# A change to a kernel

A Trainium2 kernel in raw Bass. Each change is traced through the code before it is run; then its result is given, and at the end why.

## The inputs

From the reference program:

~~~python
D_MODEL = 2048
BATCH = 1
SEQ = 1024
DEPTH = 1
CHUNK = 64
EPS = 1e-6
NEG_INF = -1e30
A_HEADS = 6
A_DK = 128
A_DV = 128
A_QF = A_HEADS * A_DK
A_WIDTH = A_HEADS * A_DV
B_HEADS = 5
B_DH = 128
B_WIDTH = B_HEADS * B_DH
B_PREV_CHUNKS = 8
B_BAND = B_PREV_CHUNKS + 1
REL_CLIP = 128
C_HEADS = 5
C_DK = 64
C_DV = 128
C_QK = C_HEADS * C_DK
C_WIDTH = C_HEADS * C_DV
ROPE_BASE = 10000.0
D_MIX = A_WIDTH + B_WIDTH + C_WIDTH
SPLIT_SIZES = (A_QF, A_QF, A_WIDTH, A_WIDTH,
               B_WIDTH, B_WIDTH, B_WIDTH, B_WIDTH,
               C_QK, C_QK, C_WIDTH, C_WIDTH)
D_IN = 2 * A_QF + 2 * A_WIDTH + 4 * B_WIDTH + 2 * C_QK + 2 * C_WIDTH
kernel_name = "hybrid_hgrn2_bandattn_retention"
_drawn_inputs = setup_inputs
def setup_inputs(seed: int = 0) -> dict:
    key = jax.random.key(seed)
    ks = jax.random.split(key, 8)
    x = jax.random.normal(ks[0], (BATCH, SEQ, D_MODEL), jnp.float32)
    w_in = jax.random.normal(ks[1], (DEPTH, D_MODEL, D_IN), jnp.float32) * D_MODEL ** -0.5
    norm_gain = 1.0 + 0.05 * jax.random.normal(ks[2], (DEPTH, D_MODEL), jnp.float32)
    lb_logits = 0.5 * jax.random.normal(ks[3], (DEPTH, A_QF), jnp.float32)
    hgrn_norm_gain = 1.0 + 0.05 * jax.random.normal(ks[4], (DEPTH, A_DV), jnp.float32)
    rel_bias = 0.1 * jax.random.normal(ks[5], (DEPTH, B_HEADS, 2 * REL_CLIP + 1), jnp.float32)
    w_out = jax.random.normal(ks[6], (DEPTH, D_MIX, D_MODEL), jnp.float32) * D_MIX ** -0.5
    final_gain = 1.0 + 0.05 * jax.random.normal(ks[7], (D_MODEL,), jnp.float32)
    return {"x": x, "w_in": w_in, "norm_gain": norm_gain, "lb_logits": lb_logits,
            "hgrn_norm_gain": hgrn_norm_gain, "rel_bias": rel_bias, "w_out": w_out,
            "final_gain": final_gain}
def setup_inputs(seed=0):
    import zlib
    import numpy as np
    out = dict(_drawn_inputs(seed))
    spreads = {}
    factors = {'hgrn_norm_gain': 3.414, 'rel_bias': 29.628}
    for name, (base, spread) in spreads.items():
        noise = np.random.default_rng([zlib.crc32(name.encode()), seed]).standard_normal(out[name].shape)
        drawn = base * np.exp(spread * noise) if base else spread * noise
        out[name] = __import__('jax').numpy.asarray(drawn.astype(out[name].dtype))
    for name, factor in factors.items():
        out[name] = (out[name] * factor).astype(out[name].dtype)
    return out
~~~

## The kernel

This version passes the check below. Parts that the changes do not touch are left out, as marked.

~~~python
from contextlib import ExitStack
import numpy as np
import concourse.bass as bass
from concourse import mybir
F32 = mybir.dt.float32
F32R = mybir.dt.float32r
I8 = mybir.dt.int8
ALU = mybir.AluOpType
ACT = mybir.ActivationFunctionType
AX_X = mybir.AxisListType.X
P = 128
D_MODEL, SEQ = 2048, 1024
# ... lines 13 to 15 left out
BLK = SEQ // P
HALF = 512
# ... lines 18 to 20 left out
A_HEADS, A_DK = 6, 128
# ... lines 22 to 59 left out
YSLOTS = 4
LEVELS = [64, 32, 16, 8, 4, 2, 1]
NL = len(LEVELS)
NM = NL - 1
# ... lines 64 to 70 stand in the diff
M0_C, M1_C = M0_B + B_HEADS * B_M0, M1_B + B_HEADS * B_M1
PARTS_C = A_HEADS * A_PARTS
M0_O = M0_C + C_HEADS * C_M0
def shape_tables():
# ... lines 75 to 80 left out
    start = np.ones((P, HALF), np.float32)
    start[:, ::P] = 0
    half = C_DK // 2
    freq = np.float32(10000.0) ** (-np.linspace(0.0, 1.0, half, dtype=np.float32))
    ang = np.arange(SEQ, dtype=np.float32)[:, None] * freq[None, :].astype(np.float32)
# ... lines 86 to 97 left out
def build(nc, xT, wi, w, wo, gain, lbl, hgain, relb, fgain, ident_d, level_d, start_d, rot_d, dec_d, outT):
    y_dram = nc.dram_tensor("y_scratch", (UNITS, P, SEQ), F32, kind="Internal").ap()
    z_dram = nc.dram_tensor("z_scratch", (TO, P, SEQ), F32, kind="Internal").ap()
    rel_dram = nc.dram_tensor("rel_scratch", (B_HEADS, BAND + P), F32, kind="Internal").ap()
    with ExitStack() as ctx:
        def sb(name, shape, dt=F32):
            return ctx.enter_context(nc.sbuf_tensor(name, shape, dt))
        def sem(name):
            return ctx.enter_context(nc.semaphore(name))
# ... lines 107 to 110 left out
        row = 4 * SEQ
        at = next_at()
        mv_hi = sb("mv_hi", [P, KB, SEQ], F32R)
        mv_lo = sb("mv_lo", [P, KB, SEQ], F32R)
        raws = over("raws", [P, RAWS, HALF], at + HK * row)
        sum_sq = [over(f"sum_sq{n}", [P, HALF], at + (HK + RAWS // 2) * row + n * row // 2) for n in range(2)]
        y_in = over("y_in", [P, YSLOTS, SEQ], at + (KB + HK) * row)
        acc_in = over("acc_in", [P, 2 * KB, SEQ], at)
# ... lines 119 to 123 left out
        arena = sb("arena", [P, 16, SEQ])
        in_hi = [over(f"in_hi{t}", [P, HK, HALF], arena_at + 8 * t * row, F32R) for t in range(2)]
        in_lo = [over(f"in_lo{t}", [P, HK, HALF], arena_at + (8 * t + 4) * row, F32R) for t in range(2)]
        x_first = over("x_first", [P, HK, HALF], arena_at + 8 * row)
        sq_first = over("sq_first", [P, HK, HALF], arena_at + 12 * row)
        rstd_at = next_at()
        rstd = sb("rstd", [P, SEQ])
# ... lines 131 to 133 left out
        part_hi = sb("part_hi", [P, HALF], F32R)
        part_lo = sb("part_lo", [P, HALF], F32R)
        stage = sb("stage", [P, SEQ])
        x_even = over("x_even", [P, SEQ], part_at)
        x_entry = [x_even, stage]
        in_raws = [over(f"in_raw{m}", [P, HALF], (at + 15 * row, at + 31 * row, rstd_at)[m // 2] + m % 2 * row // 2)
# ... lines 140 to 153 left out
        arena_r = over("arena_r", [P, 16, SEQ], arena_at, F32R)
        def arr(n):
            return arena[:, n, :]
        ones_f32 = stage[:, 0:P]
        def blocks(n):
            return arena[:, n, :].rearrange("p (c t) -> p c t", c=BLK)
        T2, GATE, VT, V, Y, ST, KDT, QE = range(8)
        K, LV1, LV0, B, T3, T1, Q, SC = range(8, 16)
# ... lines 162 to 173 left out
        def half(n):
            return slice(n * HALF, n * HALF + HALF)
# ... lines 176 to 195 left out
        prj = [ctx.enter_context(nc.psum_tensor(f"prj{n}", [P, SEQ], F32)) for n in range(2)]
        mix = [ctx.enter_context(nc.psum_tensor(f"mix{n}", [P, SEQ], F32)) for n in range(2)]
        def bank(s):
            return prj[(s // 2) % 2][:, half(s % 2)]
        def mixb(n):
            return mix[n][:, :].rearrange("p (c t) -> p c t", c=BLK)
# ... lines 202 to 232 left out
        filled = [sem("mix0_filled"), sem("mix1_filled")]
# ... lines 234 to 242 left out
        rstd_ready = sem("rstd_ready")
# ... lines 244 to 247 left out
        silu_sig = sem("silu_sig")
        silu_done = sem("silu_done")
# ... lines 250 to 258 left out
        k_ready = sem("k_ready")
# ... lines 260 to 266 left out
        qe_exp = sem("qe_exp")
        qe_ready = sem("qe_ready")
        kd_diff = sem("kd_diff")
        kd_exp = sem("kd_exp")
        kd_ready = sem("kd_ready")
        end_ready = sem("end_ready")
        state_ready = sem("state_ready")
# ... lines 274 to 280 stand in the diff
        y_stored = sem("y_stored")
        bias_in = sem("bias_in")
        bias_ready = sem("bias_ready")
# ... lines 284 to 410 left out
        def _(sp):
# ... lines 412 to 450 left out
            def store_tile(g):
                sp.wait_ge(tile_evicted, g - IN_TILES + 1)
                sp.dma_start(z_dram[g], stage[:]).then_inc(z_stored, 16)
# ... lines 454 to 541 left out
            sp.wait_ge(filled[1], M1_C + C_M1 * C_HEADS)
# ... lines 543 to 584 left out
        def _(pool):
# ... lines 586 to 588 left out
            nc.gpsimd.tensor_tensor(ones[:], ones_f32, ones_f32, ALU.mult).then_inc(ones_ready, 1)
# ... lines 590 to 605 left out
            for n in range(IN_GRANULES, W0 + 2 * OPEN):
                q, done = wslot(n), n - IN_GRANULES
                pool.wait_ge(w_in[q], 16 * (done // NG + 1))
                nc.gpsimd.tensor_scalar(w_hi[q][:], w_sum[q][:], 1.0, None, ALU.mult).then_inc(w_hi_done, 1)
# ... lines 610 to 620 left out
        def _(pe):
# ... lines 622 to 636 left out
            def project(g, stages):
# ... lines 638 to 642 left out
                for k in range(KB):
# ... lines 644 to 648 left out
                    for wt, mv in ((w_hi, mv_hi), (w_hi, mv_lo), (w_lo, mv_hi)):
                        for side in range(2):
                            last = nc.tensor.matmul(
                                prj[pair][:, half(side)], wt[wslot(q)][:, kk, :], mv[:, k, half(side)],
# ... lines 653 to 658 left out
            def fill(n, before):
                if not (isinstance(before, int) and before == 0):
                    pe.wait_ge(drained[n], before)
            def transposes(n, src, wait, value, before):
                pe.wait_ge(const_in, 112)
                pe.wait_ge(wait, value)
                fill(n, before)
                for c in range(BLK):
                    last = nc.tensor.transpose(mixb(n)[:, c, :], blocks(src)[:, c, :], ident[:])
                last.then_inc(filled[n], 1)
            def a_vtr(u):
                return transposes(0, VT, z2_in, 16 * (u + 1), A_M0 * u + 4)
            def part_sums(out, use):
# ... lines 672 to 689 stand in the diff
                    m = n % 2
                    pe.wait_ge(lv_ready, 2 * (NM * u + n + 1))
                    fill(m, (A_M0 * u + n // 2) if m == 0 else (A_M1 * u + 1 + n // 2))
                    size = LEVELS[n]
                    for c in range(BLK):
                        if n < WIDE:
                            for early in range(0, P, 2 * size):
                                late = early + size
                                out_row = early + size * (c % 2)
                                last = nc.tensor.matmul(
                                    mixb(m)[out_row:out_row + size, c, late:late + size],
                                    blocks(LV[n % 2])[:, c, early:early + size],
                                    blocks(LV[n % 2])[:, c, late:late + size], start=True, stop=True)
                        else:
                            for at in range(0, P, ROWS):
                                part = blocks(LV[n % 2])[:, c, at:at + ROWS]
                                last = nc.tensor.matmul(mixb(m)[at:at + ROWS, c, at:at + ROWS], part, part,
                                                        start=True, stop=True)
                    last.then_inc(filled[m], 1)
                return stage
            def a_kdtr(u):
                def stage():
                    transposes(1, T3, kd_ready, u + 1, A_M1 * u + 4)
                    a_vtr(u)
                return stage
            def a_state(u):
                def stage():
                    pe.wait_ge(drained[1], A_M1 * u + 5)
                    pe.wait_ge(drained[0], A_M0 * u + 5)
                    for c in range(BLK - 1):
                        last = nc.tensor.matmul(mixb(1)[:, c, :], blocks(KDT)[:, c, :],
                                                blocks(V)[:, c, :], start=True, stop=True)
                    last.then_inc(filled[1], 1)
                return stage
            def a_out(u):
                def stage():
                    pe.wait_ge(drained[1], A_M1 * u + 6)
                    pe.wait_ge(qe_ready, u + 1)
                    fill(0, A_M0 * u + 5)
                    for c in range(BLK):
                        last = nc.tensor.matmul(mixb(0)[:, c, :], blocks(V)[:, c, :],
                                                blocks(SC)[:, c, :], start=True, stop=(c == 0))
                        if c > 0:
                            last = nc.tensor.matmul(mixb(0)[:, c, :], blocks(ST)[:, c, :],
                                                    blocks(QE)[:, c, :], start=False, stop=True)
                    last.then_inc(filled[0], 1)
                return stage
            def sum_squares(n, use, half, before):
                def stage():
                    cols = slice(half * HALF, half * HALF + HALF)
                    if half == 0:
                        fill(n, before)
                    last = part_sums(mix[n][:, cols], use + half)
# ... lines 743 to 749 stand in the diff
                nk = max(2, min(p + 1, B_BAND))
                first, out_at = max(p, nk - 1) + 1 - nk, score_at(p)
                cuts = [0, nk * P] if nk < B_BAND else [0, 3 * P, nk * P]
                for lo, hi in zip(cuts, cuts[1:]):
                    keys = slice(first * P + lo, first * P + hi)
                    for wt, mv in ((BQH, BKH), (BQH, BK), (BQ, BKH)):
                        last = nc.tensor.matmul(
                            mix[0][:, out_at + lo:out_at + hi], arena_r[:, wt, p * P:p * P + P],
                            arena_r[:, mv, keys], start=(wt == BQH and mv == BKH), stop=(wt == BQ))
                last.then_inc(filled[0], 1)
            def b_ptr(i, p):
                pe.wait_ge(p_ready, BLK * i + p + 1)
                fill(1, M1_B + B_M1 * i + 2 * p)
                nk = min(p + 1, B_BAND)
                for j in range(nk):
                    last = nc.tensor.transpose(mixb(1)[:, j, :], blocks(BP[p % 2])[:, j, :], ident[:])
                last.then_inc(filled[1], 1)
            def b_pv(i, p):
                fill(1, M1_B + B_M1 * i + 2 * p + 1)
                nk = min(p + 1, B_BAND)
                for j in range(nk):
                    last = nc.tensor.matmul(mixb(1)[:, 5, :], blocks(V)[:, p + 1 - nk + j, :],
                                            blocks(BT[p % 2])[:, j, :], start=(j == 0),
                                            stop=(j == nk - 1))
                last.then_inc(filled[1], 1)
            def b_visit(i, n):
                def stage():
                    if n >= 2:
                        b_pv(i, n - 2)
                    if n < BLK:
                        b_scores(i, n)
                    if 1 <= n <= BLK:
                        b_ptr(i, n - 1)
                return stage
# ... lines 784 to 789 left out
            def c_scores(i):
                def stage():
                    pe.wait_ge(c_k, i + 1)
                    pe.wait_ge(c_rot, i + 1)
                    fill(1, M1_C + C_M1 * i + 1)
                    for c in range(BLK):
                        last = nc.tensor.matmul(mixb(1)[:, c, :], blocks(CK)[:, c, :],
                                                blocks(CQK)[:, c, :], start=True, stop=True)
                    last.then_inc(filled[1], 1)
                return stage
            def c_state(i):
                def stage():
                    pe.wait_ge(drained[1], M1_C + C_M1 * i + 1)
                    fill(0, M0_C + C_M0 * i + 1)
                    kt = arena[:, CKT, 0:BLK * C_DK].rearrange("p (c k) -> p c k", c=BLK)
                    for c in range(BLK - 1):
                        last = nc.tensor.matmul(mixb(0)[0:C_DK, c, :], kt[:, c, :],
                                                blocks(V)[:, c, :], start=True, stop=True)
                    last.then_inc(filled[0], 1)
                return stage
            def c_out(i):
                def stage():
                    pe.wait_ge(drained[0], M0_C + C_M0 * i + 2)
                    pe.wait_ge(c_qd, i + 1)
                    fill(1, M1_C + C_M1 * i + 2)
                    for c in range(BLK):
                        last = nc.tensor.matmul(mixb(1)[:, c, :], blocks(V)[:, c, :],
                                                blocks(CSC)[:, c, :], start=True, stop=(c == 0))
                        if c > 0:
                            last = nc.tensor.matmul(mixb(1)[:, c, :], blocks(CST)[:, c, :],
                                                    blocks(CQD)[:, c, :], start=False, stop=True)
                    last.then_inc(filled[1], 1)
                return stage
            def c_ss(i, half):
                return sum_squares(0, PARTS_C + 2 * i, half, M0_C + C_M0 * i + 2)
            def ones_product(n):
# ... lines 826 to 836 stand in the diff
            for st in range(OPEN, IN_STEPS):
                pe.wait_ge(in_acc_done, st - 3)
                for q in range(2):
# ... lines 840 to 845 left out
            def put(slot, *parts):
                before = stages[slot]
                def stage():
                    before()
                    for part in parts:
                        part()
# ... lines 852 to 859 stand in the diff
                put(b + 13, a_level(u, 4))
                put(b + 15, a_level(u, 5))
                put(b + 16, a_near(u))
                put(b + 17, a_kdtr(u))
                put(b + 18, a_state(u))
                put(b + 20, a_out(u))
                put(b + 22, a_ss(u, 0))
                put(b + 24 if u < A_HEADS - 1 else b + 23, a_ss(u, 1))
            for i in range(B_HEADS):
                b = B_FROM + B_EACH * i
                put(b, b_vtr(i))
                for n in range(BLK + 2):
                    put(b + 1 + n, b_visit(i, n))
            for i in range(C_HEADS - 1):
                b = C_AT[i]
                put(b, c_ktr(i), c_vtr(i))
                put(b + 1, c_scores(i))
                put(b + 2, c_state(i))
                put(b + 4, c_out(i))
                put(b + 5, c_ss(i, 0))
                put(b + 6, c_ss(i, 1))
            last_c = C_HEADS - 1
            for slot_at, part in ((223, c_ktr), (224, c_scores), (225, c_vtr), (227, c_state), (229, c_out)):
                put(slot_at, part(last_c))
            put(231, c_ss(last_c, 0))
# ... lines 885 to 910 left out
            def output_ss(n):
                pe.wait_ge(fsq_added, last_square[n] + 1)
                nc.tensor.matmul(mix[0][:, half(n)], ones[:].bitcast(F32), sum_sq[n][:], start=True,
# ... lines 914 to 922 left out
        def _(act):
# ... lines 924 to 934 left out
            def sigmoid_exp(m, at=T2):
                act.wait_ge(silu_clamped, m + 1)
                exp(arr(at), arr(at), scale=-1.0).then_inc(silu_exp, 1)
            def sigmoid_ln(m, at=T2):
                act.wait_ge(silu_exp, m + 1)
                ln(arr(at), arr(at), bias=1.0).then_inc(silu_log, 1)
            def sigmoid_inv(m, at=T2):
                act.wait_ge(silu_log, m + 1)
                exp(arr(at), arr(at), scale=-1.0).then_inc(silu_sig, 1)
            def sigmoid(m, at=T2):
                sigmoid_exp(m, at)
                sigmoid_ln(m, at)
                sigmoid_inv(m, at)
            def copy_v(fills):
                act.wait_ge(filled[0], fills)
                nc.scalar.activation(arr(V), mix[0][:], ACT.Copy).then_inc(drained[0], 1)
            def part_high(src):
                nc.scalar.activation(part_hi[:], src, ACT.Copy).then_inc(parts_hi, 1)
# ... lines 953 to 1010 left out
            def in_rms(n, nth):
                act.wait_ge(ss_ready, nth)
                inv_rms(mix[1][:, half(n)], mix[1][:, half(n)], D_MODEL, (rms_log, 1, nth)
                        ).then_inc(rstd_ready, 1)
# ... lines 1015 to 1025 left out
            def evict_until(slot):
                while pe_slot["next"] < DIRECT and 2 * NG * (pe_slot["next"] - IN_TILES + 1) <= slot:
# ... lines 1028 to 1032 left out
                    nc.scalar.activation(stage[:], prj[std_pair(g)][:], ACT.Copy).then_inc(tile_evicted, 1)
# ... lines 1034 to 1040 left out
            def a_z_second(u):
# ... lines 1042 to 1045 left out
                exp(arr(K), arr(T3), scale=-1.0).then_inc(z_sig, 1)
# ... lines 1047 to 1049 left out
            def qe_exp_of(u):
                act.wait_ge(b_ready, 2 * u + 2)
                exp(arr(QE), arr(B)).then_inc(qe_exp, 1)
                exp(end_dec[:, :], blocks(B)[:, :, P - 1]).then_inc(end_ready, 1)
# ... lines 1054 to 1070 left out
            for v in range(IN_STEPS):
# ... lines 1072 to 1082 left out
                if v == 6 * IN_PAIRS + 4:
                    act.wait_ge(w_used, 2 * 6 * IN_PAIRS)
                    load_z(0, K, z0_in)
# ... lines 1086 to 1096 left out
                    a_z_second(0)
                if v == 6 * IN_PAIRS + 9:
                    sigmoid(0, Q)
                if v == 6 * IN_PAIRS + 13:
# ... lines 1101 to 1108 stand in the diff
            load_z(2, VT, z2_in)
            qe_exp_of(0)
            h_high(13)
            def a_unit(u):
                b = A_FROM + A_EACH * u
                if u > 0:
                    a_z_first(u)
                    a_z_second(u)
                    sigmoid(2 * u, Q)
                    norm_first(0, A_M0 * u, 2 * u, u - 1)
# ... lines 1119 to 1136 stand in the diff
                evict_until(b + 6)
                for n in range(2, NM):
                    lv_exp_of(u, n)
# ... lines 1140 to 1144 left out
                exp(arr(LV0)[:, 0:HALF], arr(LV0)[:, 0:HALF]).then_inc(near_exp, 1)
                act.wait_ge(near_prod, 2 * u + 2)
                act.wait_ge(filled[1], A_M1 * u + 1)
                part_high(arr(LV0)[:, 0:HALF])
                load_z(4 * u + 4, K if u < A_HEADS - 1 else BQ, z0_in)
                if u == A_HEADS - 1:
                    load_z(TB + 1, BK, z3_in)
                act.wait_ge(silu_done, 2 * u + 2)
                load_z(4 * u + 5 if u < A_HEADS - 1 else TB + 3, T1, z1_in)
                evict_until(b + 13)
                act.wait_ge(filled[1], A_M1 * u + 5)
                nc.scalar.activation(arr(KDT), mix[1][:], ACT.Copy).then_inc(drained[1], 1)
                copy_v(A_M0 * u + 5)
                evict_until(b + 17)
                load_z(4 * u + 6, VT, z2_in)
            def norm_first(n_o, o_fills, gate, m):
                act.wait_ge(silu_done, gate)
                act.wait_ge(filled[n_o], o_fills)
                nc.scalar.activation(arr(T2), mix[n_o][:], ACT.Square).then_inc(osq_ready, 1)
                act.wait_ge(osq_ready, m + 1)
                part_high(arr(T2)[:, 0:HALF])
            def norm_second(first_used):
                act.wait_ge(first_part_used, first_used)
                part_high(arr(T2)[:, HALF:SEQ])
            def norm_ln(n_ss, ss_fills, stored):
                act.wait_ge(filled[n_ss], ss_fills)
                act.wait_ge(y_stored, stored)
                act.wait_ge(ones_ready, 2)
                ln(arr(Y), mix[n_ss][:], scale=1.0 / P, bias=eps_sb[:, 0:1]).then_inc(drained[n_ss], 1)
# ... lines 1174 to 1179 left out
                    nc.scalar.activation(arena_r[:, dst, :], arr(src), ACT.Copy).then_inc(bq_high, 1)
            for u in range(A_HEADS):
                a_unit(u)
# ... lines 1183 to 1189 stand in the diff
            def b_unit(i):
                if i > 0:
                    store_y(B0 + i - 1)
# ... lines 1193 to 1199 left out
                for n in range(BLK + 2):
# ... lines 1201 to 1216 left out
                    if 1 <= n <= BLK:
                        width = min(n, B_BAND) * P
                        act.wait_ge(filled[1], M1_B + B_M1 * i + 2 * n - 1)
                        nc.scalar.activation(arr(BT[(n - 1) % 2])[:, 0:width], mix[1][:, 0:width],
# ... lines 1221 to 1229 left out
                act.wait_ge(silu_done, 2 * A_HEADS + i + 1)
# ... lines 1231 to 1246 left out
            def c_unit(i):
# ... lines 1248 to 1253 left out
                else:
                    sigmoid(m)
                    act.wait_ge(filled[1], M1_C + C_M1 * i + 2)
# ... lines 1257 to 1266 left out
                norm_first(1, M1_C + C_M1 * i + 3, m + 1, A_HEADS + i)
                if not late:
                    scaled_k(i + 1)
# ... lines 1270 to 1276 stand in the diff
                if late:
                    store_y(UNITS - 2)
                    partner(i + 1)
# ... lines 1280 to 1293 left out
            act.wait_ge(filled[1], M1_C)
# ... lines 1295 to 1306 left out
            load_y(3)
            for n in range(4):
                first_hi(n)
# ... lines 1310 to 1316 stand in the diff
            norm_ln(0, M0_C + C_M0 * i + 3, 16 * UNITS)
            norm_exp(0, M0_C + C_M0 * i + 3)
            store_y(UNITS - 1)
            first_hi(HK - 1)
            def comb_high(idx):
                act.wait_ge(comb_sum, HK + idx + 1)
                if len(y_terms(idx)) == 2:
                    src = mix[0][:, half(idx % 2)]
# ... lines 1325 to 1341 left out
            def final_rms(n, done):
                act.wait_ge(fss_ready, done + 1)
                inv_rms(mix[0][:, half(n)], mix[0][:, half(n)], D_MODEL,
# ... lines 1345 to 1359 left out
        def _(dve):
# ... lines 1361 to 1365 left out
            def evict(g, dst):
                dve.wait_ge(w_used, std_used(g))
                return tt(arr(dst), prj[std_pair(g)][:], rstd[:], ALU.mult)
            def landed(t, dst, arrived, count):
# ... lines 1370 to 1372 left out
                return tt(arr(dst), arr(dst), rstd[:], ALU.mult)
            def silu_clamp(m, at=T2):
                ts(arr(at), arr(T1), -SAFE, None, ALU.max).then_inc(silu_clamped, 1)
# ... lines 1376 to 1379 left out
            def silu_finish(m, dst, scale, at=T2):
                dve.wait_ge(silu_sig, m + 1)
                stt(out=arr(dst), in0=arr(T1), scalar=scale, in1=arr(at), op0=ALU.mult,
                    op1=ALU.mult).then_inc(silu_done, 1)
            def states(m, n, rows, st, fills, decay):
                dve.wait_ge(filled[n], fills)
                for c in range(BLK - 1):
                    cur = blocks(st)[0:rows, c + 1, :]
                    inc = mixb(n)[0:rows, c, :]
                    if c == 0:
                        new = nc.vector.tensor_copy(cur, inc)
                    else:
                        dve.wait_ge(state_ready, (BLK - 2) * m + c)
                        new = stt(out=cur, in0=blocks(st)[0:rows, c, :], scalar=decay(c), in1=inc,
                                  op0=ALU.mult, op1=ALU.add)
# ... lines 1395 to 1398 left out
            def first_lo_of(i):
                dve.wait_ge(in_comb_hi, i + 1)
                stt(out=in_lo[0][:, i, :], in0=x_first[:, i, :], scalar=gain_sb[:, i:i + 1],
                    in1=in_hi[0][:, i, :].bitcast(F32), op0=ALU.mult, op1=ALU.subtract).then_inc(in_comb_lo, 1)
# ... lines 1403 to 1406 left out
            def in_comb_add(idx):
                if len(in_terms(idx)) == 2:
# ... lines 1409 to 1412 left out
                    stt(out=mix[0][:, half(e)], in0=x_entry[e][:, half(0)], scalar=gain_sb[:, k:k + 1],
                        in1=mix[0][:, half(e)], op0=ALU.mult, op1=ALU.add if sign > 0 else ALU.subtract
                        ).then_inc(in_sum, 1)
            def in_comb_low(idx):
# ... lines 1417 to 1419 left out
                if len(in_terms(idx)) == 2:
                    new = tt(out, mix[0][:, half(e)], hi, ALU.subtract)
                else:
                    k = HK * in_terms(idx)[0][0] + idx % HK
                    new = stt(out=out, in0=x_entry[e][:, half(0)], scalar=gain_sb[:, k:k + 1], in1=hi,
                              op0=ALU.mult, op1=ALU.subtract)
                new.then_inc(in_comb_lo, 1)
            def in_add_square(q):
# ... lines 1428 to 1435 left out
                if q in (0, HK):
                    new = nc.vector.tensor_copy(mix[1][:, half(n)], square)
                elif q == sum_done[n]:
                    new = tt(square, mix[1][:, half(n)], square, ALU.add)
                else:
                    new = tt(mix[1][:, half(n)], mix[1][:, half(n)], square, ALU.add)
                new.then_inc(in_sq_added, 1)
            def in_accumulate(st):
# ... lines 1444 to 1447 left out
                for c, sign in IN_PRODUCTS[j][4]:
                    out = in_acc(p, c)
                    if j < 2:
                        last = (nc.vector.tensor_copy(out, bank(st)) if sign > 0
                                else ts(out, bank(st), -1.0, None, ALU.mult))
# ... lines 1453 to 1455 left out
            def in_scale(k):
                v, p, c = spills[k]
                dve.wait_ge(rstd_ready, 2)
                dve.wait_ge(in_acc_done, v + 1)
                out = in_acc(p, c)
                by = rstd[:, half(c[1])] if v == IN_STEPS - 1 else mix[1][:, half(c[1])]
                if v == IN_STEPS - 1:
                    dve.wait_ge(rstd_ready, 3)
                tt(out, out, by, ALU.mult).then_inc(in_scaled, 1)
            def h_low(s):
                k = H_ROWS[s]
                dve.wait_ge(h_hi, s + 1)
                stt(out=mv_lo[:, k, :], in0=x_row(k), scalar=gain_sb[:, k:k + 1],
                    in1=mv_hi[:, k, :].bitcast(F32), op0=ALU.mult, op1=ALU.subtract).then_inc(h_lo, 1)
# ... lines 1470 to 1478 left out
            def bounds():
# ... lines 1480 to 1482 left out
                tt(lb_all[:, 2, :], lb_all[:, 0, :], lb_all[:, 1, :], ALU.mult).then_inc(start_dve, 1)
# ... lines 1484 to 1486 left out
                ts(lb_all[:, 1, :], lb_all[:, 0, :], -1.0, 1.0, ALU.mult, ALU.add).then_inc(start_dve, 1)
# ... lines 1488 to 1490 left out
            def lv_diff_of(u, n):
                size = LEVELS[n]
                if n >= 2:
                    m = n % 2
                    dve.wait_ge(filled[m], (A_M0 * u + n // 2) if m == 0 else (A_M1 * u + 1 + n // 2))
                b, lv = lv_view(B, size), lv_view(LV[n % 2], size)
                ref = b[:, :, 0, size - 1:size].to_broadcast([P, SEQ // (2 * size), size])
                tt(lv[:, :, 1, :], b[:, :, 1, :], ref, ALU.subtract).then_inc(lv_diff, 1)
                tt(lv[:, :, 0, :], ref, b[:, :, 0, :], ALU.subtract).then_inc(lv_diff, 1)
# ... lines 1500 to 1505 stand in the diff
                tt(lv[:, :, 0, :], lv[:, :, 0, :], lv_view(K, size)[:, :, 0, :],
                   ALU.mult).then_inc(lv_ready, 1)
            def near_diff_of(u):
                dve.wait_ge(filled[0], A_M0 * u + 3)
                b = lv_view(B, 1)
                tt(arr(LV0)[:, 0:HALF], b[:, :, 1, 0], b[:, :, 0, 0], ALU.subtract).then_inc(near_diff, 1)
            def near_mult(u):
                dve.wait_ge(near_exp, u + 1)
                near = arr(LV0)[:, 0:HALF]
                tt(near, near, lv_view(Q, 1)[:, :, 1, 0], ALU.mult).then_inc(near_prod, 1)
                dve.wait_ge(near_prod, 2 * u + 1)
                tt(near, near, lv_view(K, 1)[:, :, 0, 0], ALU.mult).then_inc(near_prod, 1)
            def part_low(src, use):
                dve.wait_ge(parts_hi, use + 1)
                tt(part_lo[:], src, part_hi[:].bitcast(F32), ALU.subtract).then_inc(parts_split, 1)
            def near_drain(u):
                dve.wait_ge(filled[0], A_M0 * u + 4)
                dve.wait_ge(drained[1], A_M1 * u + 4)
                nc.vector.memset(wait_pad[:], 0.0)
                odd = blocks(SC).rearrange("p c (t two) -> p c t two", two=2)[:, :, :, 1]
                mask = level[:, NM - WIDE:NM - WIDE + 1, 1::2].to_broadcast([P, BLK, P // 2])
                nc.vector.copy_predicated(odd, mask, mix[0][:, 0:HALF].rearrange(
                    "p (c t) -> p c t", c=BLK)).then_inc(drained[0], 1)
            def lv_drain(u, n):
                m, size = n % 2, LEVELS[n]
                dve.wait_ge(filled[m], (A_M0 * u + 1 + n // 2) if m == 0 else (A_M1 * u + 2 + n // 2))
                dve.wait_ge(drained[1 - m], (A_M1 * u + 1 + n // 2) if m == 0 else (A_M0 * u + 1 + n // 2))
                if n < WIDE:
                    for early in range(0, P, 2 * size):
                        late = early + size
                        for odd in range(2):
                            row = early + size * odd
                            last = nc.vector.tensor_copy(blocks(SC)[early:early + size, odd::2, late:late + size],
                                                         mixb(m)[row:row + size, odd::2, late:late + size])
# ... lines 1540 to 1543 left out
                nc.vector.copy_predicated(blocks(SC), mask, mixb(m)).then_inc(drained[m], 1)
            def a_head(u):
                nc.vector.tensor_copy(lb_now[:], lb_all[:, :, u:u + 1]).then_inc(lb_copied, 1)
                dve.wait_ge(z0_in, 16 * (u + 1))
                ts(arr(LV1), arr(K), -SAFE, None, ALU.max).then_inc(z_clamped, 1)
                dve.wait_ge(z_clamped, u + 1)
                ts(arr(LV0), arr(K), SAFE, 0.0, ALU.add, ALU.min).then_inc(z_under, 1)
                dve.wait_ge(z1_in, 16 * (2 * u + 1))
                silu_clamp(2 * u, Q)
            def a_logf(u):
# ... lines 1554 to 1556 left out
                stt(out=arr(LV0), in0=arr(LV0), scalar=lb_now[:, 2, :], in1=arr(B), op0=ALU.mult,
# ... lines 1558 to 1560 left out
                tt(arr(LV0), arr(LV0), arr(T3), ALU.subtract).then_inc(logf_ready, 1)
            def a_key(u):
                dve.wait_ge(z_sig, u + 1)
                stt(out=arr(K), in0=arr(LV1), scalar=lb_now[:, 1, :], in1=arr(K), op0=ALU.mult,
                    op1=ALU.mult).then_inc(k_ready, 1)
            def a_scan(u):
                dve.wait_ge(logf_ready, u + 1)
                for half in range(2):
                    cols = slice(half * HALF, half * HALF + HALF)
                    nc.vector.tensor_tensor_scan(arr(B)[:, cols], scan_mask[:], arr(LV0)[:, cols], 0.0,
                                                 ALU.mult, ALU.add).then_inc(b_ready, 1)
            def kd_diff_of(u):
                dve.wait_ge(b_ready, 2 * u + 2)
# ... lines 1574 to 1585 stand in the diff
            def qe_mult(u):
                dve.wait_ge(qe_exp, u + 1)
                tt(arr(QE), arr(QE), arr(Q), ALU.mult).then_inc(qe_ready, 1)
            def a_unit(u):
                if u > 0:
                    a_logf(u)
                    a_key(u)
                    a_scan(u)
# ... lines 1594 to 1613 stand in the diff
                    if n + 2 < NM:
                        lv_diff_of(u, n + 2)
                    if n == 4:
                        near_diff_of(u)
# ... lines 1618 to 1623 left out
                        dve.wait_ge(z1_in, 16 * (2 * u + 2))
                        silu_clamp(2 * u + 1)
                    if n + 2 < NM:
                        lv_mult(u, n + 2)
# ... lines 1628 to 1634 stand in the diff
                dve.wait_ge(end_ready, u + 1)
                states(u, 1, P, ST, A_M1 * u + 6, lambda c: end_dec[:, c:c + 1])
            def a_finish_out(u):
                scale_y(u, u, 2 * u + 2, 0, A_M0 * u + 6, hgain_sb[:, 0:1])
            def rms_y(u, m, n, scale):
                dve.wait_ge(orms_ready, m + 1)
                stt(out=arr(Y), in0=mix[n][:], scalar=scale, in1=arr(Y), op0=ALU.mult,
                    op1=ALU.mult).then_inc(drained[n], 1)
            def gate_y(gate, n, o_drain):
                dve.wait_ge(drained[n], o_drain)
                dve.wait_ge(silu_done, gate)
                tt(arr(Y), arr(Y), arr(GATE), ALU.mult).then_inc(y_ready, 1)
# ... lines 1647 to 1661 left out
            for v in range(IN_STEPS):
# ... lines 1663 to 1675 left out
                if 1 <= v < OPEN:
                    for q in range(3 * v - 3, min(3 * v, HK)):
                        in_add_square(q)
# ... lines 1679 to 1685 stand in the diff
                    if sp_of[0] == v:
                        in_scale(k)
                if v in h_at:
# ... lines 1689 to 1696 left out
                if v == 6 * IN_PAIRS + 11:
                    a_scan(0)
                if v == 6 * IN_PAIRS + 12:
# ... lines 1700 to 1706 stand in the diff
            for u in range(A_HEADS):
                a_unit(u)
            def b_block(i, p):
                nk = min(p + 1, B_BAND)
                w, m = nk * P, p % 2
                dve.wait_ge(filled[0], M0_B + B_M0 * i + 2 + p)
                if p >= 2:
                    dve.wait_ge(filled[1], M1_B + B_M1 * i + 2 * p - 3)
                stt(out=arr(BP[m])[:, 0:w], in0=mix[0][:, score_at(p):score_at(p) + w], scalar=B_DH ** -0.5,
                    in1=bias[:, 0:w][:, ::-1], op0=ALU.mult, op1=ALU.add).then_inc(drained[0], 1)
# ... lines 1717 to 1722 left out
                ts(arr(BP[m])[:, 0:w], arr(BP[m])[:, 0:w], row_inv[:, m, :], None,
                   ALU.mult).then_inc(p_ready, 1)
            def b_out(i, p):
                if p == 0:
                    dve.wait_ge(y_stored, 16 * (B0 + i) + 16)
                dve.wait_ge(filled[1], M1_B + B_M1 * i + 2 * p + 2)
                nc.vector.tensor_copy(blocks(Y)[:, p, :], mixb(1)[:, 5, :]).then_inc(drained[1], 1)
# ... lines 1730 to 1740 left out
            def b_unit(i):
# ... lines 1742 to 1763 left out
                dve.wait_ge(silu_done, 2 * A_HEADS + i + 1)
                dve.wait_ge(drained[1], M1_B + B_M1 * (i + 1))
                tt(arr(Y), arr(Y), arr(GATE), ALU.mult).then_inc(y_ready, 1)
            landed(TB + 2, VT, z2_in, A_HEADS + 1).then_inc(v_ready, 1)
            b_qk(0)
            part_low(arr(T2)[:, 0:HALF], PARTS_C - 2)
            b_low(0)
            part_low(arr(T2)[:, HALF:SEQ], PARTS_C - 1)
# ... lines 1772 to 1786 left out
            def rotate(i):
                dve.wait_ge(c_partner, 4 * i + 4)
                tt(arr(T3), arr(T3), arr(CSIN), ALU.mult).then_inc(c_sin, 1)
                tt(arr(CQK), arr(CQK), arr(CCOS), ALU.mult).then_inc(c_cos, 1)
# ... lines 1791 to 1793 left out
            def q_decay(i):
                dve.wait_ge(c_rot, i + 1)
                dve.wait_ge(cdec_in, 16 * i + 16)
                if i > 0:
                    dve.wait_ge(filled[1], M1_C + C_M1 * i)
                tt(blocks(CQD), blocks(CQK), dec[:, None, P:2 * P].to_broadcast([P, BLK, P]),
                   ALU.mult).then_inc(c_qd, 1)
            def key_decay(i):
                dve.wait_ge(filled[1], M1_C + C_M1 * i + 1)
                ts(arena[:, CKT, 0:BLK * C_DK].rearrange("p (c k) -> p c k", c=BLK),
                   mixb(1)[:, :, C_DK:P], dec[:, 2 * P:2 * P + 1], C_DK ** -0.5, ALU.mult,
                   ALU.mult).then_inc(drained[1], 1)
            def score_decay(i):
                dve.wait_ge(filled[1], M1_C + C_M1 * i + 2)
                tt(blocks(CSC), mixb(1), dec[:, None, 0:P].to_broadcast([P, BLK, P]),
                   ALU.mult).then_inc(drained[1], 1)
# ... lines 1810 to 1918 left out
            def scale_half(n, first, end):
                dve.wait_ge(fin_rstd, 2 - n)
                for t in range(first, end):
                    out = acc(t // 2, (t % 2, n))
                    stt(out=out, in0=out, scalar=fgain_sb[:, t:t + 1], in1=mix[0][:, half(n)],
                        op0=ALU.mult, op1=ALU.mult).then_inc(out_ready, 1)
# ... lines 1925 to 1939 left out
def layouts(x, w_in, norm_gain, lb_logits, hgrn_norm_gain, rel_bias, w_out, final_gain):
    sizes = [A_HEADS * A_DK] * 4 + [B_HEADS * B_DH] * 4 + [C_HEADS * C_DK] * 2 + [C_HEADS * P] * 2
    at = np.concatenate([[0], np.cumsum(sizes)])
# ... lines 1943 to 1976 left out
~~~

## The check

Each version is built for the chip and then run in the instruction-level simulator with its race detector on. The run must end, and the outputs must be finite and agree with the reference within bounds. A version can fail by a data race, a semaphore race, a deadlock, NaN or inf, wrong values, a read of memory that it has not written, or a refusal by the build. The simulator fills memory that was never written with NaN and refuses most reads of bytes that still belong to an earlier tile.

## Change 1, to the kernel above

~~~diff
--- before.py
+++ after.py
@@ -64,7 +64,7 @@
 WIDE = 2
 ROWS = 32
 A_M0, A_M1 = 6, 7
-A_PARTS = 5
+A_PARTS = 3
 B_M0, B_M1 = 1 + BLK, 2 * BLK
 C_M0, C_M1 = 3, 3
 M0_B, M1_B = A_HEADS * A_M0, A_HEADS * A_M1
@@ -274,7 +274,6 @@
         parts_hi = sem("parts_hi")
         parts_split = sem("parts_split")
         first_part_used = sem("first_part_used")
-        diag_prod = sem("diag_prod")
         osq_ready = sem("osq_ready")
         orms_ready = sem("orms_ready")
         y_ready = sem("y_ready")
@@ -672,18 +671,23 @@
                 pe.wait_ge(parts_split, use + 1)
                 nc.tensor.matmul(out, ones[:], part_hi[:], start=True, stop=False)
                 return nc.tensor.matmul(out, ones[:], part_lo[:], start=False, stop=True)
-            def a_diag(u, side):
+            def a_diag(u):
                 def stage():
-                    if side == 0:
-                        pe.wait_ge(rstd_ready, 3)
-                        fill(1, A_M1 * u)
-                    last = part_sums(mix[1][:, half(side)], A_PARTS * u + side)
-                    last.then_inc(first_part_used if side == 0 else filled[1], 1)
+                    pe.wait_ge(rstd_ready, 3)
+                    pe.wait_ge(k_ready, u + 1)
+                    pe.wait_ge(silu_done, 2 * u + 1)
+                    fill(1, A_M1 * u)
+                    for c in range(BLK):
+                        for at in range(0, P, ROWS):
+                            last = nc.tensor.matmul(mixb(1)[at:at + ROWS, c, at:at + ROWS],
+                                                    blocks(K)[:, c, at:at + ROWS], blocks(Q)[:, c, at:at + ROWS],
+                                                    start=True, stop=True)
+                    last.then_inc(filled[1], 1)
                 return stage
             def a_near(u):
                 def stage():
                     fill(0, A_M0 * u + 3)
-                    part_sums(mix[0][:, 0:HALF], A_PARTS * u + 2).then_inc(filled[0], 1)
+                    part_sums(mix[0][:, 0:HALF], A_PARTS * u).then_inc(filled[0], 1)
                 return stage
             def a_level(u, n):
                 def stage():
@@ -743,7 +747,7 @@
                     last.then_inc(first_part_used if half == 0 else filled[n], 1)
                 return stage
             def a_ss(u, half):
-                return sum_squares(1, A_PARTS * u + 3, half, A_M1 * u + 6)
+                return sum_squares(1, A_PARTS * u + 1, half, A_M1 * u + 6)
             def b_scores(i, p):
                 pe.wait_ge(bq_low, 2 * i + 2)
                 fill(0, M0_B + B_M0 * i + 1 + p)
@@ -826,11 +830,6 @@
                 pe.wait_ge(in_sq_added, sum_done[n] + 1)
                 nc.tensor.matmul(mix[1][:, half(n)], ones[:].bitcast(F32), stage[:, half(1)], start=True,
                                  stop=True).then_inc(ss_ready, 1)
-            def a_diag_level(u):
-                def stage():
-                    a_diag(u, 1)()
-                    a_level(u, 0)()
-                return stage
             pe.wait_ge(ones_ready, 3)
             for n in range(2 * OPEN):
                 in_product(n, range(GRAN * (n // OPEN), GRAN * (n // OPEN) + GRAN))
@@ -852,8 +851,8 @@
                 stages[slot] = stage
             for u in range(A_HEADS):
                 b = A_FROM + A_EACH * u
-                put(b + 6, a_diag(u, 0))
-                put(b + 8, a_diag_level(u))
+                put(b + 7, a_diag(u))
+                put(b + 8, a_level(u, 0))
                 put(b + 9, a_level(u, 1))
                 put(b + 11, a_level(u, 2))
                 put(b + 12, a_level(u, 3))
@@ -1101,8 +1100,6 @@
                     kd_exp_of(0)
                     lv_exp_of(0, 0)
             act.wait_ge(in_comb_lo, HK + IN_COMBS)
-            act.wait_ge(diag_prod, 1)
-            part_high(arr(SC)[:, 0:HALF])
             lv_exp_of(0, 1)
             h_high(12)
             act.wait_ge(w_used, IN_GRANULES)
@@ -1119,18 +1116,14 @@
                     kd_exp_of(u)
                     qe_exp_of(u)
                     lv_exp_of(u, 0)
-                    norm_second(2 * u)
+                    norm_second(u)
                     norm_ln(1, A_M1 * u, 16 * u)
-                    act.wait_ge(diag_prod, u + 1)
-                    part_high(arr(SC)[:, 0:HALF])
                     norm_exp(1, A_M1 * u)
                     evict_until(b + 4)
                 act.wait_ge(silu_done, 2 * u + 1)
                 load_z(4 * u + 3, T1, z1_in)
                 if u > 0:
                     lv_exp_of(u, 1)
-                act.wait_ge(first_part_used, 2 * u + 1)
-                part_high(arr(SC)[:, HALF:SEQ])
                 if u == 0:
                     h_high(14)
                     h_high(15)
@@ -1183,7 +1176,7 @@
             norm_first(0, M0_B, 2 * A_HEADS, A_HEADS - 1)
             load_bias(0)
             b_high(0)
-            norm_second(2 * A_HEADS)
+            norm_second(A_HEADS)
             norm_ln(1, M1_B, 16 * A_HEADS)
             norm_exp(1, M1_B)
             evict_until(A_FROM + A_EACH * A_HEADS + 4)
@@ -1270,7 +1263,7 @@
                     if i < C_HEADS - 3:
                         act.wait_ge(silu_done, m + 1)
                         load_z(TC + 3 * i + 5, T1, z1_in)
-                norm_second(2 * A_HEADS + i + 1)
+                norm_second(A_HEADS + i + 1)
                 norm_ln(0, M0_C + C_M0 * i + 3, 16 * (C0 + i) + 16)
                 norm_exp(0, M0_C + C_M0 * i + 3)
                 evict_until(b + 6)
@@ -1310,7 +1303,7 @@
             for n in range(4, HK):
                 load_y(n)
             norm_first(1, M1_C + C_M1 * i + 3, m, A_HEADS + i)
-            norm_second(2 * A_HEADS + i + 1)
+            norm_second(A_HEADS + i + 1)
             sigmoid(m, GATE)
             for n in range(4, HK - 1):
                 first_hi(n)
@@ -1500,6 +1493,7 @@
             def lv_mult(u, n):
                 size = LEVELS[n]
                 lv = lv_view(LV[n % 2], size)
+                dve.wait_ge(silu_done, 2 * u + 1)
                 dve.wait_ge(lv_exp, NM * u + n + 1)
                 tt(lv[:, :, 1, :], lv[:, :, 1, :], lv_view(Q, size)[:, :, 1, :],
                    ALU.mult).then_inc(lv_ready, 1)
@@ -1574,12 +1568,8 @@
                 dve.wait_ge(k_ready, u + 1)
                 ends = blocks(B)[:, :, P - 1:P].to_broadcast([P, BLK, P])
                 tt(blocks(T3), ends, blocks(B), ALU.subtract).then_inc(kd_diff, 1)
-            def a_diag_prod(u):
+            def a_query(u):
                 silu_finish(2 * u, Q, A_DK ** -0.5, Q)
-                dve.wait_ge(silu_done, 2 * u + 1)
-                if u > 0:
-                    dve.wait_ge(filled[0], A_M0 * u)
-                tt(arr(SC), arr(Q), arr(K), ALU.mult).then_inc(diag_prod, 1)
             def kd_mult(u):
                 dve.wait_ge(kd_exp, u + 1)
                 tt(arr(T3), arr(T3), arr(K), ALU.mult).then_inc(kd_ready, 1)
@@ -1594,20 +1584,20 @@
                     kd_diff_of(u)
                     part_low(arr(T2)[:, 0:HALF], A_PARTS * u - 2)
                     lv_diff_of(u, 0)
-                    a_diag_prod(u)
+                    a_query(u)
                     part_low(arr(T2)[:, HALF:SEQ], A_PARTS * u - 1)
                     lv_diff_of(u, 1)
                     qe_mult(u)
-                    part_low(arr(SC)[:, 0:HALF], A_PARTS * u)
                     kd_mult(u)
                     lv_mult(u, 0)
                     a_finish_out(u - 1)
-                part_low(arr(SC)[:, HALF:SEQ], A_PARTS * u + 1)
                 lv_mult(u, 1)
                 if u == 0:
                     h_low(14)
                     h_low(15)
                 dve.wait_ge(filled[1], A_M1 * u + 1)
+                if u > 0:
+                    dve.wait_ge(filled[0], A_M0 * u)
                 tt(blocks(SC), mixb(1), ident[:, None, :].to_broadcast([P, BLK, P]),
                    ALU.mult).then_inc(drained[1], 1)
                 for n in range(NM):
@@ -1628,7 +1618,7 @@
                     if n == 4:
                         near_mult(u)
                         silu_finish(2 * u + 1, GATE, 1.0)
-                        part_low(arr(LV0)[:, 0:HALF], A_PARTS * u + 2)
+                        part_low(arr(LV0)[:, 0:HALF], A_PARTS * u)
                 near_drain(u)
                 if u < A_HEADS - 1:
                     a_head(u + 1)
@@ -1679,7 +1669,6 @@
                 if v == IN_STEPS - 1:
                     dve.wait_ge(w_split, IN_GRANULES)
                     nc.vector.tensor_copy(rstd[:], mix[1][:]).then_inc(rstd_ready, 1)
-                    part_low(arr(SC)[:, 0:HALF], 0)
                     lv_mult(0, 0)
                 in_accumulate(v)
                 for k, sp_of in enumerate(spills):
@@ -1700,7 +1689,7 @@
                     kd_diff_of(0)
                     lv_diff_of(0, 0)
                 if v == 6 * IN_PAIRS + 13:
-                    a_diag_prod(0)
+                    a_query(0)
                     lv_diff_of(0, 1)
             h_low(12)
             h_low(13)
~~~

### Trace

1. Hunks in order.
- `A_PARTS` goes 5 to 3, which shifts the use numbers on `parts_hi` and `parts_split`, and `PARTS_C` becomes 18.
- The `diag_prod` semaphore is removed.
- PE: `a_diag` becomes 32x32 products of K and Q into `mix[1]`, with waits on `rstd_ready`, `k_ready`, `silu_done` and `drained[1]`.
- `a_near` and `a_ss` are renumbered, `a_diag_level` goes, and `a_diag` moves to slot b+7 with level 0 alone at b+8.
- ACT: the `part_high(arr(SC)...)` calls and their waits go, and the `norm_second` counts are halved on the A side.
- DVE: `lv_mult` gains a wait on `silu_done`. `a_diag_prod` becomes `a_query`, losing the `silu_done` wait, the `filled[0]` wait and the SC write.
- DVE: the `part_low(SC)` calls go, and the `filled[0]` wait moves before the diagonal `tt`.

2. Is the new matmul legal? It takes `blocks(K)[:, c, at:at + ROWS]` as [128,32] fp32, moves [128,32], and writes 32 partitions starting at 0, 32, 64 or 96. That is the form of the `else` branch of `a_level`. Each product has `start=True, stop=True`. Block c occupies 128 fp32, so four blocks share a bank. Clearing written-bits there harms no open accumulation, because every product is complete in itself.

3. `tt(blocks(SC), mixb(1), ident...)` still reads all of `mix[1]`, yet only the diagonal 32x32 blocks are fresh. Are the rest unwritten or non-finite? For u=0, `in_rms` and `in_add_square` have written both halves on all partitions, leaving finite rstd values. For u=1 to 5, the sum-of-squares products wrote both halves. Finite times 0 is 0. The diagonal of K^T Q sums over the 128 features and equals the old ones-sum of Q*K. Values hold.

4. PE operand order. K comes from `a_key`, which increments `k_ready`, and PE waits u+1. Q comes from `silu_finish(2u, Q)`, giving `silu_done` 2u+1, and PE waits for exactly that. `mix[1]` was last read by `norm_ln(1, A_M1 * u, ...)`, whose increment brings `drained[1]` to 7u, and `fill(1, 7u)` waits for it. For u=0, `rstd_ready` 3 comes from the DVE copy that reads `mix[1]`.

5. Who overwrites K and Q after PE reads them? ACT waits `filled[1]` 7u+1 before `load_z(4 * u + 4, K ...)`. The DVE waits the same count before the diagonal `tt`, and only later reaches `a_head(u + 1)` with its clamp into Q. Both reads are protected.

6. Part numbers. Unit 0 uses 0 (near), 1 and 2 (squares); unit 3 uses 9, 10, 11; unit 5 uses 15, 16, 17. On the DVE, T2 in unit u takes 3u-2 and 3u-1: u=1 gives 1 and 2, u=5 gives 13 and 14. The trailing `PARTS_C - 2` and `PARTS_C - 1` are 16 and 17. C begins at 18. All agree.

7. `first_part_used` now rises only in `sum_squares` with half 0. Unit u-1 brings it to u, and `norm_second(u)` asks u; the last A unit gives 6, and C gives 6+i+1. All agree. Is `part_hi` free for the near split? ACT waits `filled[1]` 7u+1, later than the squares' fill 7u, so it is. The near fill precedes `filled[0]` 6(u+1), on which the next `norm_first` waits.

8. SC reuse. `a_out(u-1)` reads SC and makes `filled[0]` 6u; the moved wait asks for 6u before the `tt`. Closed. With the first SC write of unit 0 now later, its aliases in the arena are under less pressure.

9. Circular waits? In unit u, `a_diag` needs the key and query finished. The DVE reaches `a_query` before it waits for `filled[1]` 7u+1, and its earlier part waits depend on squares already scheduled in unit u-1. No cycle appears in the printed lines.

10. The removed `dve.wait_ge(silu_done, 2 * u + 1)` also stood ahead of everything after `a_diag_prod` on the DVE. Which later DVE reads of Q lost it? `lv_mult` has its own wait now. `near_mult` follows `lv_mult`. `qe_mult` reads Q too: `dve.wait_ge(qe_exp, u + 1)` then `tt(arr(QE), arr(QE), arr(Q), ALU.mult)`.

11. The order for u=1: `a_query(1)`, `part_low(arr(T2)[:, HALF:SEQ], 2)`, `lv_diff_of(1, 1)`, `qe_mult(1)`, `kd_mult(1)`, then `lv_mult(1, 0)`. The new `silu_done` wait in `lv_mult` comes after `qe_mult`. So `silu_finish(2, Q)` writes Q and `qe_mult(1)` reads it with no own-semaphore wait between.

12. Could another wait cover it indirectly? `part_low` waits `parts_hi` 3. ACT reaches that third increment through `norm_second(1)`, which waits `first_part_used` 1; PE gives that after `parts_split` for use 1, produced by the `part_low` placed before `a_query`. ACT's own waits up to there include `silu_done` 2 in `norm_first`, not 3. `lv_diff_of(1, 1)` has n<2 and waits for nothing. `qe_exp` 2 needs only `b_ready` 4, from the scan before `a_query`. None follows completion of the Q write. The same holds for u=2 through 5.

13. Does DVE queue order suffice? The Trainium skill's VectorE page states that the drain does not make a same-engine read-after-write safe, though one intervening operation removed the staleness it measured. Three operations intervene here, so silicon may be correct. The check, however, judges semaphore ordering. The surrounding code waits on its own DVE semaphores for such cases: `k_ready` in `kd_diff_of`, `near_prod` in `near_mult`, `state_ready` in `states`, and `drained[n]` in `gate_y`. The pair is unordered in that sense.

14. For u=0, the lines issuing `qe_mult(0)` are left out, so nothing is claimed there. Unit 1 already shows the gap in printed lines.

15. Weighing: arithmetic, counts, PSUM coverage and buffer reuse all close. The fault is `qe_mult(u)` reading Q after `silu_finish(2 * u, Q, ...)` with the removed wait unreplaced until `lv_mult`. It exists on every schedule from unit 1 on. The forecast is a data race on Q reported by the detector. The remaining doubt is whether intervening operations on one engine are accepted as order.

Verdict before the run: it fails with a data race (chance of passing: 17 in 100).

### Result

The version failed with a data race.

~~~text
RaceCondition: Single-core race (core 0)
READ(arena) without proper synchronization with prior op WRITE(arena) which is DVE instruction #626, but this READ is only synchronized with DVE instructions through #625.
Prior Instruction I-18656 : DVE TensorScalarPtr wait:S[silu_sig]>=3 out=[dt.float32@arena_set+14336:[[16384, 128], [1, 1024]]] in=[dt.float32@arena_set+13312:[[16384, 128], [1, 1024]], 0.08838834764831845, dt.float32@arena_set+14336:[[16384, 128], [1, 1024]]] op0=AluOpType.mult reverse0=False op1=AluOpType.mult reverse1=False apply_transpose=False is_tensor_scalar_addr=False is_scalar_tensor_tensor=True is_tensor_tensor_scan=False negate_second_output=False  update:S[silu_done]++1
Current Instruction I-18662 : DVE TensorTensor wait:S[qe_exp]>=2 out=[dt.float32@arena_set+7168:[[16384, 128], [1, 1024]]] in=[dt.float32@arena_set+7168:[[16384, 128], [1, 1024]], dt.float32@arena_set+14336:[[16384, 128], [1, 1024]]] op=AluOpType.mult  update:S[qe_ready]++1
~~~

## Trying a fix

Steps 10 to 12 found this. I-18656 is `silu_finish(2, Q, ...)`, the WRITE numbered DVE #626. I-18662 is `qe_mult(1)`, whose READ has only `qe_exp` 2 and sync through #625. `qe_mult` must wait for `silu_done` 2u+1 itself, because the wait in `lv_mult` comes later.

~~~diff
--- before.py
+++ after.py
@@ -1575,4 +1575,5 @@
                 tt(arr(T3), arr(T3), arr(K), ALU.mult).then_inc(kd_ready, 1)
             def qe_mult(u):
+                dve.wait_ge(silu_done, 2 * u + 1)
                 dve.wait_ge(qe_exp, u + 1)
                 tt(arr(QE), arr(QE), arr(Q), ALU.mult).then_inc(qe_ready, 1)
~~~

`silu_done` 2u+1 is the increment of the query's own write, so the read of Q in `qe_mult(u)` follows it in every unit. The increment precedes the wait in DVE order for u of 1 and above, so no cycle arises; for unit 0 that order is likely but rests on a left-out call. The other printed readers of Q wait in `lv_mult` or in `a_diag`. A second fault hidden behind this stop is the main risk, though counts and buffer reuse close. Chance of passing: 88 in 100.

The patched version passed the check.

The run confirms that the wait in `qe_mult` cures the fault under the check; the patched version was not run on a chip. It gives up nothing of the change. After it, the waits in `lv_mult` repeat it in units 1 to 5. The forecast says "The other printed readers of Q wait in `lv_mult` or in `a_diag`", but `near_mult` has no `silu_done` wait and relies on the earlier one in `lv_mult`. That the increment precedes the wait in unit 0 rested on a left-out call; the patched run, which ended without a deadlock, bears it out.

## Why change 1 failed

The deciding rule, from the checker's report and the Trainium skill's VectorE page, is that queue order alone does not order a same-engine read after a write. Before the change, the `silu_done` wait in `a_diag_prod` stood ahead of `qe_mult`. Three DVE operations stand between write and read, so a chip would likely read Q correctly; that was not run.

The trace in hindsight. The forecast before the first run was right. Steps 10 to 12 decided it and hold: they list the readers of Q that lost the wait, place `qe_mult(1)` before `lv_mult(1, 0)`, and show that no other wait covers the pair. The patched version, which adds only that wait, passed.

Step 15's doubt, whether the check accepts intervening operations as order, is settled: it does not. Step 14 leaves unit 0 open because its `qe_mult` line is left out; the run of the patched version reported nothing there. Step 8's remark on SC aliases rests on unprinted use.

To carry over. When an edit removes or moves a wait, alone or with its instruction, list every later access that the wait ordered, on that engine's queue or through it on another engine, and check that each one still follows some wait that gives the same order.
